# A change to a kernel

A Trainium2 kernel in Tile. Each change is traced through the code before it is run; then its result is given, and at the end why.

## The inputs

From the reference program:

~~~python
D_MODEL = 1024
BATCH = 1
SEQ = 512
DEPTH = 1
ATTN_HEADS = 8
ATTN_HEAD_DIM = 64
ATTN_V_DIM = 2 * ATTN_HEAD_DIM
Q_BLOCK = 128
NUM_BUCKETS = 32
MAX_DISTANCE = 128
SSM_EXPAND = 2
SSM_D_INNER = SSM_EXPAND * D_MODEL
SSM_HEAD_DIM = 64
SSM_HEADS = SSM_D_INNER // SSM_HEAD_DIM
SSM_GROUPS = 4
SSM_HEADS_PER_GROUP = SSM_HEADS // SSM_GROUPS
SSM_STATE = 128
SSM_CONV = 4
SSM_CHUNK = 128
D_FF = 2816
FFN_CONV = 3
RMS_EPS = 1e-6
SUBLN_EPS = 1e-5
Q_COLS = ATTN_HEADS * 2 * ATTN_HEAD_DIM
K_COLS = ATTN_HEADS * 2 * ATTN_HEAD_DIM
V_COLS = ATTN_HEADS * ATTN_V_DIM
Z_COLS = SSM_D_INNER
BC_COLS = SSM_GROUPS * SSM_STATE
XBC_COLS = SSM_D_INNER + 2 * BC_COLS
DT_COLS = SSM_HEADS
GATE_COLS = 2 * D_MODEL
IN_COLS = Q_COLS + K_COLS + V_COLS + Z_COLS + XBC_COLS + DT_COLS + GATE_COLS
kernel_name = "hybrid_diffattn_mamba2_gated_convffn"
~~~

The reference program's inputs, by name, type and shape:

~~~text
x: float32 [1, 512, 1024]
rel_bias: float32 [32, 8]
norm_mix_g: float32 [1, 1024]
w_in: float32 [1, 1024, 10272]
q_norm_g: float32 [1, 64]
k_norm_g: float32 [1, 64]
lambda_q1: float32 [1, 64]
lambda_k1: float32 [1, 64]
lambda_q2: float32 [1, 64]
lambda_k2: float32 [1, 64]
attn_subln_g: float32 [1, 128]
conv_ssm_w: float32 [1, 4, 3072]
conv_ssm_b: float32 [1, 3072]
dt_bias: float32 [1, 32]
a_log: float32 [1, 32]
d_skip: float32 [1, 32]
ssm_norm_g: float32 [1, 2048]
w_proj_attn: float32 [1, 1024, 1024]
w_proj_ssm: float32 [1, 2048, 1024]
w_out: float32 [1, 1024, 1024]
norm_ffn_g: float32 [1, 1024]
w_up: float32 [1, 1024, 5632]
conv_ffn_w: float32 [1, 3, 5632]
conv_ffn_b: float32 [1, 5632]
w_down: float32 [1, 2816, 1024]
~~~

## The kernel

This version passes the check below.

~~~python
import math
from contextlib import ExitStack
import numpy as np
import concourse.bass as bass
import concourse.tile as tile
from concourse import mybir
from concourse._compat import with_exitstack
F32 = mybir.dt.float32
F32R = mybir.dt.float32r
I32 = mybir.dt.int32
AF = mybir.ActivationFunctionType
ALU = mybir.AluOpType
AX = mybir.AxisListType
PSUM = bass.MemoryType.PSUM
DRAM = bass.MemoryType.DRAM
P = 128
S = 512
D = 1024
NK = 8
NCH = 4
NG = 4
HPG = 8
NH = 8
DFF_T = 22
NEG = -1.0e30
LAM_INIT = 0.8 - 0.6 * math.exp(-0.3 * 0)
C_G1 = 0
C_CW = C_G1 + 8
C_CB = C_CW + 96
C_G2 = C_CB + 24
C_FW = C_G2 + 8
C_FB = C_FW + 132
C_SG = C_FB + 44
C_QG = C_SG + 1
C_KG = C_QG + 1
C_N = C_KG + 1
class Weights:
    def __init__(self, tc, ctx, ws, ahead):
        self.nc, self.tc, self.ws, self.ahead = tc.nc, tc, ws, ahead
        self.raw = ctx.enter_context(tc.tile_pool(name="wraw", bufs=3))
        self.parts = ctx.enter_context(tc.tile_pool(name="wparts", bufs=4))
        self.at = 0
        self.ready = []
        self.pool_units = frozenset(range(63, 81))
    def load(self, ahead=None):
        nc = self.nc
        with self.tc.high_priority(offset=ahead or self.ahead):
            raw = self.raw.tile([P, 1024], F32, name="wr")
            nc.sync.dma_start(out=raw, in_=self.ws[self.at])
            hi = self.parts.tile([P, 1024], F32R, name="wh")
            nc.scalar.copy(out=hi, in_=raw)
            lo = self.parts.tile([P, 1024], F32R, name="wl")
            eng = nc.gpsimd if self.at in self.pool_units else nc.vector
            eng.tensor_sub(out=lo, in0=raw, in1=hi.bitcast(F32))
        self.at += 1
        self.ready.append((hi, lo))
    def next(self):
        if not self.ready:
            self.load()
        return self.ready.pop(0)
@with_exitstack
def block_kernel(ctx, tc, xt, ws, cols, heads, lams, dskip, ssmg, relb, ident_d, ut_d, onehot_d, mline_d, out):
    nc = tc.nc
    V, A, G, T = nc.vector, nc.scalar, nc.gpsimd, nc.tensor
    const = ctx.enter_context(tc.tile_pool(name="const", bufs=1))
    small = ctx.enter_context(tc.tile_pool(name="small", bufs=4))
    dram = ctx.enter_context(tc.tile_pool(name="scratch", bufs=1, space=DRAM))
    mm = ctx.enter_context(tc.tile_pool(name="mm", bufs=3, space=PSUM))
    tpp = ctx.enter_context(tc.tile_pool(name="tpp", bufs=2, space=PSUM))
    sm_ctx = ExitStack()
    sm = sm_ctx.enter_context(tc.tile_pool(name="sm", bufs=3, space=PSUM, reuse_waits="tile"))
    def cst(name, shape, src):
        t = const.tile(shape, F32, name=name)
        nc.sync.dma_start(out=t, in_=src)
        return t
    def rsqrt(v, out_t, n, scale=None):
        it = small.tile([P, 16], I32, name="rsi")[:, :n]
        y = small.tile([P, 16], F32, name="rsy")[:, :n]
        t = small.tile([P, 16], F32, name="rst")[:, :n]
        V.tensor_scalar(out=it, in0=v.bitcast(I32), scalar1=1, scalar2=None, op0=ALU.logical_shift_right)
        V.tensor_scalar(out=y.bitcast(I32), in0=it, scalar1=-1, scalar2=0x5F3759DF, op0=ALU.mult, op1=ALU.add)
        for step in range(3):
            V.scalar_tensor_tensor(out=t, in0=y, scalar=-0.5, in1=y, op0=ALU.mult, op1=ALU.mult)
            V.tensor_mul(out=t, in0=t, in1=v)
            V.scalar_tensor_tensor(out=out_t if step == 2 else y, in0=t, scalar=1.5, in1=y, op0=ALU.add, op1=ALU.mult)
    ident = const.tile([P, P], F32, name="ident")
    ones = const.tile([P, P], F32, name="ones")
    pc = const.tile([P, C_N], F32, name="pc")
    W = Weights(tc, ctx, ws, 600)
    xg_ctx = ExitStack()
    xg_pool = xg_ctx.enter_context(tc.tile_pool(name="xg", bufs=1))
    xH = [xg_pool.tile([P, S], F32R, name=f"xH{k}") for k in range(NK)]
    xL = [xg_pool.tile([P, S], F32R, name=f"xL{k}") for k in range(NK)]
    V.memset(ones, 1.0)
    def row_scale(sqs, n, col, bc, pool, alt):
        ps = [(alt if t < 2 else tpp).tile([P, S], F32, name="sm" if t < 2 else "tp") for t in range(4)]
        for k, sq in enumerate(sqs):
            for t in range(4):
                T.matmul(ps[t][:, 0:1], lhsT=sq(t), rhs=ones[:, 0:1], start=(k == 0), stop=(k == n - 1))
        v = small.tile([P, 4], F32, name="rsv")
        for t in range(4):
            V.tensor_scalar(out=v[:, t:t + 1], in0=ps[t][:, 0:1], scalar1=1.0 / D, scalar2=1e-6, op0=ALU.mult, op1=ALU.add)
        rsqrt(v, col, 4)
        pb = tpp.tile([P, S], F32, name="tp")
        dg = pool.tile([P, 4, P], F32, name="diag")
        for t in range(4):
            V.tensor_scalar(out=dg[:, t], in0=ident, scalar1=col[:, t:t + 1], scalar2=None, op0=ALU.mult)
            T.matmul(pb[:, t * P:(t + 1) * P], lhsT=ones, rhs=dg[:, t], start=True, stop=True)
        A.copy(out=bc, in_=pb)
    r_col = const.tile([P, 4], F32, name="r_col")
    rh_col = const.tile([P, 4], F32, name="rh_col")
    r_bc = const.tile([P, S], F32, name="r_bc")
    mid_ctx = ExitStack()
    with tc.tile_pool(name="x0", bufs=1, side="right", reuse_waits="tile") as x0:
        with tc.high_priority(offset=100000):
            nc.sync.dma_start(out=pc, in_=cols)
            xa = [x0.tile([P, 2, S], F32, name=f"x{k}") for k in range(NK // 2)]
            for k in range(NK // 2):
                nc.sync.dma_start(out=xa[k], in_=xt[:, 2 * k:2 * k + 2])
                if k == 1:
                    W.load(100000)
            nc.sync.dma_start(out=ident, in_=ident_d)
            def squares():
                for k in range(NK):
                    xk = xa[k // 2][:, k % 2]
                    g1 = pc[:, C_G1 + k:C_G1 + k + 1]
                    A.activation(out=xH[k], in_=xk, func=AF.Identity, scale=g1, bias=0.0)
                    V.scalar_tensor_tensor(out=xL[k], in0=xk, scalar=g1, in1=xH[k].bitcast(F32),
                                           op0=ALU.mult, op1=ALU.subtract)
                    sq = x0.tile([P, S], F32, name="sq", bufs=4)
                    if k == 7:
                        V.tensor_mul(out=sq, in0=xk, in1=xk)
                    elif k % 2:
                        G.tensor_mul(out=sq, in0=xk, in1=xk)
                    else:
                        A.activation(out=sq, in_=xk, func=AF.Square)
                    if k == 0:
                        tot = sq
                    else:
                        V.tensor_add(out=tot, in0=tot, in1=sq)
                yield lambda t: tot[:, t * P:(t + 1) * P]
            row_scale(squares(), 1, r_col, r_bc, x0, sm)
    V.tensor_scalar(out=rh_col, in0=r_col, scalar1=0.5, scalar2=None, op0=ALU.mult)
    ut = cst("ut", [P, P], ut_d)
    hd = cst("hd", [32, 2], heads)
    dsk = cst("dsk", [P, 32], dskip.partition_broadcast(P))
    hw = const.tile([P, 120], F32, name="hw")
    V.tensor_scalar(out=hw, in0=pc[:, C_CW:C_CW + 120], scalar1=0.5, scalar2=None, op0=ALU.mult)
    def ctile(get, n, rH, rL):
        ps = mm.tile([P, S], F32, name="mm")
        for k in range(n):
            h, l = get(k)
            T.matmul(ps, lhsT=h, rhs=rH(k), start=(k == 0), stop=False)
            T.matmul(ps, lhsT=h, rhs=rL(k), start=False, stop=False)
            T.matmul(ps, lhsT=l, rhs=rH(k), start=False, stop=(k == n - 1))
        return ps
    def in_ctile():
        h, l = W.next()
        return ctile(lambda k: (h[:, k * P:(k + 1) * P], l[:, k * P:(k + 1) * P]), NK,
                     lambda k: xH[k], lambda k: xL[k])
    def in_block(done):
        u = [W.next() for _ in range(2)]
        for t in range(4):
            ps = mm.tile([P, S], F32, name="mm")[:, :256]
            for k in range(NK):
                h, l = (w[:, (k % 4) * 256:(k % 4 + 1) * 256] for w in u[k // 4])
                sl = slice(t * P, (t + 1) * P)
                T.matmul(ps, lhsT=xH[k][:, sl], rhs=h, start=(k == 0), stop=False)
                T.matmul(ps, lhsT=xH[k][:, sl], rhs=l, start=False, stop=False)
                T.matmul(ps, lhsT=xL[k][:, sl], rhs=h, start=False, stop=(k == NK - 1))
            done(t, ps)
    qcol = const.tile([P, 4, NCH, 32], F32, name="qcol")
    etot = const.tile([P, 32, NCH], F32, name="etot")
    cum_d = dram.tile([NG, NCH, HPG, P], F32, name="cum_d")
    etot_d = dram.tile([32, NCH], F32, name="etot_d")
    line_d = dram.tile([NH, 384], F32, name="line_d")
    ps_dt = in_ctile()
    with tc.tile_pool(name="dtp", bufs=1, side="right", reuse_waits="tile") as dp:
        def rt(name):
            return dp.tile([32, S], F32, name=name)
        nega = dp.tile([32, 1], F32, name="nega")
        tmp, ab, e, u, dtr, cum, ecum = (rt(n) for n in ("tmp", "ab", "e", "u", "dtr", "cum", "ecum"))
        V.tensor_mul(out=tmp, in0=ps_dt[0:32, :], in1=r_bc[0:32, :])
        A.activation(out=ab, in_=tmp, func=AF.Abs, bias=hd[:, 0:1], scale=1.0)
        A.activation(out=e, in_=ab, func=AF.Exp, scale=-1.0)
        V.tensor_scalar(out=u, in0=e, scalar1=1.0, scalar2=None, op0=ALU.add)
        A.activation(out=ab, in_=u, func=AF.Ln)
        V.scalar_tensor_tensor(out=u, in0=u, scalar=-1.0, in1=e, op0=ALU.add, op1=ALU.subtract)
        V.tensor_scalar(out=tmp, in0=tmp, scalar1=hd[:, 0:1], scalar2=0.0, op0=ALU.add, op1=ALU.max)
        V.tensor_sub(out=tmp, in0=tmp, in1=u)
        V.tensor_add(out=dtr, in0=tmp, in1=ab)
        A.activation(out=nega, in_=hd[:, 1:2], func=AF.Exp)
        adt, dtw = e, ab
        V.tensor_scalar(out=adt, in0=dtr, scalar1=nega[:, 0:1], scalar2=-1.0, op0=ALU.mult, op1=ALU.mult)
        for c in range(NCH):
            sl = slice(c * P, (c + 1) * P)
            V.tensor_tensor_scan(out=cum[:, sl], data0=ones[0:32, :], data1=adt[:, sl], initial=0.0,
                                 op0=ALU.mult, op1=ALU.add)
        for g in range(NG):
            nc.sync.dma_start(out=cum_d[g].rearrange("c h l -> h c l"),
                              in_=cum[g * HPG:(g + 1) * HPG, :].rearrange("h (c l) -> h c l", c=NCH))
        A.activation(out=ecum, in_=cum, func=AF.Exp)
        for c in range(NCH):
            sl = slice(c * P, (c + 1) * P)
            A.activation(out=dtw[:, sl], in_=cum[:, sl], func=AF.Exp, scale=-1.0, bias=cum[:, c * P + P - 1:c * P + P])
        V.tensor_mul(out=dtw, in0=dtw, in1=dtr)
        nc.sync.dma_start(out=etot_d, in_=ecum.rearrange("h (c l) -> h c l", c=NCH)[:, :, P - 1])
        nc.sync.dma_start(out=etot, in_=etot_d.partition_broadcast(P))
        pq = sm.tile([P, S], F32, name="sm")
        for i, src in enumerate((dtr, cum, ecum, dtw)):
            for c in range(NCH):
                o = (i * NCH + c) * 32
                T.transpose(out=pq[:, o:o + 32], in_=src[:, c * P:(c + 1) * P], identity=ident[0:32, 0:32])
        A.copy(out=qcol.rearrange("p a c h -> p (a c h)"), in_=pq)
    accp = mid_ctx.enter_context(tc.tile_pool(name="accp", bufs=1, side="right", reuse_waits="tile"))
    acc = [accp.tile([P, S], F32, name=f"acc{c}") for c in range(8)]
    c01 = const.tile([P, 2], F32, name="c01")
    gqk = const.tile([P, 1], F32, name="gqk")
    def att_consts(bp):
        rb = bp.tile([32, 2 * NH], F32, name="xc", bufs=3)
        nc.sync.dma_start(out=rb[:, :NH], in_=relb)
        nc.sync.dma_start(out=rb[:, NH:], in_=relb[31].partition_broadcast(32))
        oh = bp.tile([32, 384], F32, name="xdt")
        nc.sync.dma_start(out=oh, in_=onehot_d)
        ml = bp.tile([NH, 384], F32, name="xw")
        nc.sync.dma_start(out=ml, in_=mline_d)
        V.tensor_sub(out=rb[:, :NH], in0=rb[:, :NH], in1=rb[:, NH:])
        pl = sm.tile([P, S], F32, name="sm")
        T.matmul(pl[0:NH, 0:384], lhsT=rb[:, :NH], rhs=oh, start=True, stop=True)
        V.tensor_add(out=ml, in0=ml, in1=pl[0:NH, 0:384])
        nc.sync.dma_start(out=line_d, in_=ml)
        lm = bp.tile([P, 4, 64], F32, name="t1")
        nc.sync.dma_start(out=lm, in_=lams.partition_broadcast(P))
        lp = bp.tile([P, 2, 64], F32, name="y")
        V.tensor_mul(out=lp, in0=lm[:, 0::2, :], in1=lm[:, 1::2, :])
        ls = small.tile([P, 2], F32, name="ls")
        V.tensor_reduce(out=ls, in_=lp, axis=AX.X, op=ALU.add)
        A.activation(out=ls, in_=ls, func=AF.Exp)
        V.memset(c01[:, 0:1], 1.0)
        V.scalar_tensor_tensor(out=c01[:, 1:2], in0=ls[:, 1:2], scalar=-LAM_INIT, in1=ls[:, 0:1],
                               op0=ALU.add, op1=ALU.subtract)
        V.scalar_tensor_tensor(out=gqk, in0=pc[:, C_QG:C_QG + 1], scalar=0.125, in1=pc[:, C_KG:C_KG + 1],
                               op0=ALU.mult, op1=ALU.mult)
    ssd_ctx = ExitStack()
    sp = ssd_ctx.enter_context(tc.tile_pool(name="ssd", bufs=2, side="right", reuse_waits="tile"))
    def bch(colt, q, c, g):
        return colt[:, q, c, g * HPG:(g + 1) * HPG].unsqueeze(2).to_broadcast([P, HPG, 64])
    def conv_tile(ct, dst):
        ps = in_ctile()
        raw = sp.tile([P, S + 3], F32, name="raw")
        G.memset(raw[:, 0:3], 0.0)
        V.tensor_mul(out=raw[:, 3:], in0=ps, in1=r_bc)
        w = [hw[:, ct * 4 + j:ct * 4 + j + 1] for j in range(4)]
        A.activation(out=dst, in_=raw[:, 3:], func=AF.Identity, scale=w[3], bias=hw[:, 96 + ct:97 + ct])
        for j in (2, 1, 0):
            V.scalar_tensor_tensor(out=dst, in0=raw[:, j:j + S], scalar=w[j], in1=dst, op0=ALU.mult, op1=ALU.add)
        A.activation(out=raw[:, 0:S], in_=dst, func=AF.Tanh)
        V.scalar_tensor_tensor(out=dst, in0=raw[:, 0:S], scalar=1.0, in1=dst, op0=ALU.add, op1=ALU.mult)
    def ssd_in(g):
        st = {}
        todo = []
        def to_tokens(src, dst):
            tp = mm.tile([P, S], F32, name="mm")
            for c in range(NCH):
                T.transpose(out=tp[:, c * P:(c + 1) * P], in_=src[:, c * P:(c + 1) * P], identity=ident)
            for c in range(NCH):
                A.copy(out=dst(c), in_=tp[:, c * P:(c + 1) * P])
        def later(n):
            while len(todo) > n:
                to_tokens(*todo.pop(0))
        st["B"] = sp.tile([P, S], F32, name="Bc")
        conv_tile(16 + g, st["B"])
        st["C"] = sp.tile([P, S], F32, name="Cc")
        conv_tile(20 + g, st["C"])
        st["Bt"] = sp.tile([P, NCH, P], F32, name="Bt")
        todo.append((st["B"], lambda c: st["Bt"][:, c]))
        st["x"] = [sp.tile([P, S], F32, name="xtok", bufs=6) for _ in range(NCH)]
        for j in range(4):
            xc = sp.tile([P, S], F32, name="xc", bufs=3)
            conv_tile(4 * g + j, xc)
            later(1)
            todo.append((xc, lambda c, j=j: st["x"][c][:, j * P:(j + 1) * P]))
        st["z"] = [sp.tile([P, S], F32, name="sz", bufs=5) for _ in range(4)]
        for b in range(2):
            def done(t, ps):
                zs = st["z"][t][:, b * 256:(b + 1) * 256]
                zt = sp.tile([P, 256], F32, name="zt")
                A.activation(out=zs, in_=ps, func=AF.Copy, scale=rh_col[:, t:t + 1])
                A.activation(out=zt, in_=ps, func=AF.Tanh, scale=rh_col[:, t:t + 1])
                V.scalar_tensor_tensor(out=zs, in0=zt, scalar=1.0, in1=zs, op0=ALU.add, op1=ALU.mult)
                if b == 0 and t in (1, 3):
                    later(1 if t == 1 else 0)
            in_block(done)
        st["gb"] = sp.tile([P, S], F32, name="gb")
        nc.sync.dma_start(out=st["gb"], in_=ssmg[g].partition_broadcast(P))
        return st
    def ssd_core(g, st):
        yH = sp.tile([P, 4, S], F32R, name="yH", bufs=1)
        yL = sp.tile([P, 4, S], F32R, name="yL", bufs=1)
        h3 = lambda t: t.rearrange("p (h d) -> p h d", h=HPG)
        def pre(c):
            cs = slice(c * P, (c + 1) * P)
            xk = st["x"][c]
            dec = sp.tile([P, HPG, P], F32, name="dec", bufs=3)
            nc.sync.dma_start(out=dec, in_=cum_d[g, c].partition_broadcast(P))
            for h in range(HPG):
                A.activation(out=dec[:, h], in_=dec[:, h], func=AF.Relu, scale=-1.0,
                             bias=qcol[:, 1, c, g * HPG + h:g * HPG + h + 1])
            A.activation(out=dec, in_=dec, func=AF.Exp, scale=-1.0)
            pcb = sm.tile([P, S], F32, name="sm")[:, :P]
            T.matmul(pcb, lhsT=st["B"][:, cs], rhs=st["C"][:, cs], start=True, stop=True)
            cb = sp.tile([P, P], F32, name="cb")
            V.tensor_mul(out=cb, in0=pcb, in1=ut)
            V.tensor_mul(out=dec, in0=dec, in1=cb.unsqueeze(1).to_broadcast([P, HPG, P]))
            xdt = sp.tile([P, S], F32, name="xdt")
            V.tensor_mul(out=h3(xdt), in0=h3(xk), in1=bch(qcol, 0, c, g))
            xw = None
            if c < NCH - 1:
                xw = sp.tile([P, S], F32, name="xw")
                G.tensor_mul(out=h3(xw), in0=h3(xk), in1=bch(qcol, 3, c, g))
            t1 = sp.tile([P, S], F32, name="t1")
            G.tensor_mul(out=h3(t1), in0=h3(xk),
                         in1=dsk[:, g * HPG:(g + 1) * HPG].unsqueeze(2).to_broadcast([P, HPG, 64]))
            return dec, xdt, xw, t1
        def flip(cs, y):
            tp = tpp.tile([P, S], F32, name="tp")
            for j in range(4):
                T.transpose(out=tp[:, j * P:(j + 1) * P], in_=y[:, j * P:(j + 1) * P], identity=ident)
            tp3 = tp.rearrange("p (j l) -> p j l", j=4)
            A.copy(out=yH[:, :, cs], in_=tp3)
            V.tensor_sub(out=yL[:, :, cs], in0=tp3, in1=yH[:, :, cs].bitcast(F32))
        late = []
        state = None
        nxt = pre(0)
        for c in range(NCH):
            cs = slice(c * P, (c + 1) * P)
            dec, xdt, xw, t1 = nxt
            if c > 0:
                yo = sm.tile([P, S], F32, name="sm")
                T.matmul(yo, lhsT=st["C"][:, cs], rhs=state, start=True, stop=True)
                t2 = sp.tile([P, S], F32, name="t2", bufs=1)
                V.tensor_mul(out=h3(t2), in0=h3(yo), in1=bch(qcol, 2, c, g))
                G.tensor_add(out=t1, in0=t1, in1=t2)
            if c < NCH - 1:
                pst = sm.tile([P, S], F32, name="sm")
                T.matmul(pst, lhsT=st["Bt"][:, c], rhs=xw, start=True, stop=True)
                ns = sp.tile([P, S], F32, name="state")
                if c == 0:
                    A.copy(out=ns, in_=pst)
                else:
                    G.tensor_mul(out=h3(ns), in0=h3(state),
                                 in1=etot[:, g * HPG:(g + 1) * HPG, c:c + 1].to_broadcast([P, HPG, 64]))
                    V.tensor_add(out=ns, in0=ns, in1=pst)
                state = ns
                nxt = pre(c + 1)
            yd = sm.tile([P, S], F32, name="sm")
            for h in range(HPG):
                T.matmul(yd[:, h * 64:(h + 1) * 64], lhsT=dec[:, h], rhs=xdt[:, h * 64:(h + 1) * 64],
                         start=True, stop=True)
            y = sp.tile([P, S], F32, name="y")
            V.tensor_add(out=y, in0=t1, in1=yd)
            G.tensor_mul(out=y, in0=y, in1=st["z"][c])
            ss = small.tile([P, 1], F32, name="ss")
            A.activation(out=t1, in_=y, func=AF.Square, accum_out=ss)
            v = small.tile([P, 1], F32, name="ssv")
            V.tensor_scalar(out=v, in0=ss, scalar1=1.0 / S, scalar2=1e-5, op0=ALU.mult, op1=ALU.add)
            rs = small.tile([P, 1], F32, name="ssr")
            rsqrt(v, rs, 1)
            V.scalar_tensor_tensor(out=y, in0=y, scalar=rs[:, 0:1], in1=st["gb"], op0=ALU.mult, op1=ALU.mult)
            late.append((cs, y))
            if len(late) > 1:
                flip(*late.pop(0))
        flip(*late.pop(0))
        return yH, yL
    def ssd_proj(g, yH, yL):
        for q in range(4):
            h, l = W.next()
            for i in range(2):
                c = 2 * q + i
                ps = ctile(lambda k: (h[:, (i * 4 + k) * P:(i * 4 + k + 1) * P], l[:, (i * 4 + k) * P:(i * 4 + k + 1) * P]),
                           4, lambda k: yH[:, k, :], lambda k: yL[:, k, :])
                if g == 0:
                    A.copy(out=acc[c], in_=ps)
                else:
                    V.tensor_add(out=acc[c], in0=acc[c], in1=ps)
    st = ssd_in(0)
    prev = None
    for g in range(NG):
        ys = ssd_core(g, st)
        if prev is not None:
            ssd_proj(g - 1, *prev)
        prev = ys
        if g + 1 < NG:
            st = ssd_in(g + 1)
    att_consts(sp)
    ssd_proj(NG - 1, *prev)
    ssd_ctx.close()
    ya_pool = mid_ctx.enter_context(tc.tile_pool(name="ya", bufs=1, side="right", reuse_waits="tile"))
    yaH = [ya_pool.tile([P, S], F32R, name=f"yaH{h}") for h in range(NH)]
    yaL = [ya_pool.tile([P, S], F32R, name=f"yaL{h}") for h in range(NH)]
    gp = mid_ctx.enter_context(tc.tile_pool(name="gt", bufs=1, side="right", reuse_waits="tile"))
    att_ctx = ExitStack()
    ap = att_ctx.enter_context(tc.tile_pool(name="att", bufs=2, side="right", reuse_waits="tile"))
    def att_in():
        st = {}
        for nm in ("q", "k"):
            raw = ap.tile([P, 4, 4, 64], F32, name="qk", bufs=4)
            ss = ap.tile([P, 16], F32, name="qkss")
            def done(t, ps):
                A.copy(out=raw[:, t].rearrange("p a d -> p (a d)"), in_=ps)
                sq = ap.tile([P, 4, 64], F32, name="qksq")
                A.activation(out=sq.rearrange("p a d -> p (a d)"), in_=ps, func=AF.Square, scale=r_col[:, t:t + 1])
                V.tensor_reduce(out=ss[:, t * 4:(t + 1) * 4], in_=sq, axis=AX.X, op=ALU.add)
            in_block(done)
            v = small.tile([P, 16], F32, name="qkv")
            V.tensor_scalar(out=v, in0=ss, scalar1=1.0 / 64, scalar2=1e-6, op0=ALU.mult, op1=ALU.add)
            rr = small.tile([P, 16], F32, name="qkr")
            rsqrt(v, rr, 16)
            V.tensor_mul(out=rr.rearrange("p (t a) -> p t a", t=4), in0=rr.rearrange("p (t a) -> p t a", t=4),
                         in1=r_col.unsqueeze(2).to_broadcast([P, 4, 4]))
            G.tensor_mul(out=raw.rearrange("p t a d -> p (t a) d"), in0=raw.rearrange("p t a d -> p (t a) d"),
                         in1=rr.unsqueeze(2).to_broadcast([P, 16, 64]))
            st[nm] = raw
        vt = ap.tile([P, 4, 256], F32, name="vt")
        def done(t, ps):
            A.activation(out=vt[:, t], in_=ps, func=AF.Copy, scale=r_col[:, t:t + 1])
        in_block(done)
        st["v"] = vt
        return st
    pending = []
    def drain(n):
        while len(pending) > n:
            pending.pop(0)()
    def att_head(h, st):
        hh = h % 2
        vt = st["v"]
        tps = []
        for nm in ("q", "k"):
            tp = tpp.tile([P, S], F32, name="tp")
            for t in range(4):
                T.transpose(out=tp[:, t * P:(t + 1) * P],
                            in_=st[nm][:, t, 2 * hh:2 * hh + 2, :].rearrange("p a d -> p (a d)"), identity=ident)
            tps.append(tp)
        tq, tk = tps
        qL = ap.tile([P, S], F32R, name="qL", bufs=1)
        qq, ks = [], []
        for m in range(2):
            a, b = slice(m * 64, m * 64 + 64), slice(64 - m * 64, 128 - m * 64)
            q2 = ap.tile([P, S], F32R, name=f"qq{m}")
            A.copy(out=q2[a], in_=tq[a])
            A.copy(out=q2[b], in_=tq[a])
            V.tensor_sub(out=qL[a], in0=tq[a], in1=q2[a].bitcast(F32))
            qq.append(q2)
        for m in range(2):
            a, b = slice(m * 64, m * 64 + 64), slice(64 - m * 64, 128 - m * 64)
            k2 = ap.tile([P, S], F32R, name=f"ks{m}")
            A.activation(out=k2[a], in_=tk[a], func=AF.Copy, scale=gqk[a, 0:1])
            V.scalar_tensor_tensor(out=k2[b], in0=tk[a], scalar=gqk[a, 0:1], in1=k2[a].bitcast(F32),
                                   op0=ALU.mult, op1=ALU.subtract)
            ks.append(k2)
        hold = {}
        b0 = ap.tile([P, 256], F32, name="b0", bufs=1)
        nc.sync.dma_start(out=b0, in_=bass.AP(tensor=line_d.tensor, offset=line_d.offset + 384 * h, ap=[[1, P], [1, 256]]))
        bias = ap.tile([P, 256], F32, name="bias")
        G.tensor_copy(out=bias, in_=bass.AP(tensor=b0.tensor, offset=b0.offset + 255, ap=[list(b0.ap[0]), [-1, 256]]))
        def values(i, a):
            n = (i + 1) * P
            if i == 0:
                hold["po"] = pop.tile([P, S], F32, name="po")
            po = hold["po"]
            tp = tpp.tile([P, S], F32, name="tp")
            for b in range(i + 1):
                T.transpose(out=tp[:, b * P:(b + 1) * P], in_=a[:, b * P:(b + 1) * P], identity=ident)
            aT = ap.tile([P, S], F32, name="aT")
            A.copy(out=aT[:, :n], in_=tp[:, :n])
            for b in range(i + 1):
                T.matmul(po[:, i * P:(i + 1) * P], lhsT=aT[:, b * P:(b + 1) * P], rhs=vt[:, b, hh * P:(hh + 1) * P],
                         start=(b == 0), stop=(b == i))
            if i == 3:
                norm(po)
        def norm(po):
            o = ap.tile([P, 4, P], F32, name="o", bufs=1)
            sq = ap.tile([P, 4, P], F32, name="osq", bufs=1)
            A.activation(out=sq.rearrange("p a d -> p (a d)"), in_=po, func=AF.Square)
            v = small.tile([P, 4], F32, name="ov")
            V.tensor_reduce(out=v, in_=sq, axis=AX.X, op=ALU.add)
            V.tensor_scalar(out=v, in0=v, scalar1=1.0 / P, scalar2=1e-5, op0=ALU.mult, op1=ALU.add)
            rr = small.tile([P, 4], F32, name="orr")
            rsqrt(v, rr, 4)
            V.tensor_scalar(out=rr, in0=rr, scalar1=1.0 - LAM_INIT, scalar2=None, op0=ALU.mult)
            V.tensor_mul(out=o, in0=po.rearrange("p (a d) -> p a d", a=4), in1=rr.unsqueeze(2).to_broadcast([P, 4, P]))
            pending.append(lambda: finish(o))
        def finish(o):
            tp = tpp.tile([P, S], F32, name="tp")
            for t in range(4):
                T.transpose(out=tp[:, t * P:(t + 1) * P], in_=o[:, t], identity=ident)
            sg = pc[:, C_SG:C_SG + 1]
            A.activation(out=yaH[h], in_=tp, func=AF.Copy, scale=sg)
            V.scalar_tensor_tensor(out=yaL[h], in0=tp, scalar=sg, in1=yaH[h].bitcast(F32),
                                   op0=ALU.mult, op1=ALU.subtract)
        for i in range(4):
            n = (i + 1) * P
            nb = min(n, 256)
            pr, nm, ss = [], small.tile([P, 2], F32, name="nm"), small.tile([P, 2], F32, name="es")
            for m in range(2):
                lg = lgp.tile([P, S], F32, name="lg")
                a = slice(m * 64, m * 64 + 64)
                T.matmul(lg[:, :n], lhsT=qq[m][:, i * P:(i + 1) * P], rhs=ks[m][:, :n], start=True, stop=False)
                T.matmul(lg[:, :n], lhsT=qL[a, i * P:(i + 1) * P], rhs=ks[m][a, :n], start=False, stop=True)
                V.tensor_add(out=lg[:, n - nb:n], in0=lg[:, n - nb:n], in1=bias[:, 256 - nb:256])
                V.tensor_reduce(out=nm[:, m:m + 1], in_=lg[:, :n], axis=AX.X, op=ALU.max, negate=True)
                p_ = ap.tile([P, S], F32, name="p", bufs=5)
                A.activation(out=p_[:, :n], in_=lg[:, :n], func=AF.Exp, bias=nm[:, m:m + 1], accum_out=ss[:, m:m + 1])
                pr.append(p_)
            V.reciprocal(out=ss, in_=ss)
            V.tensor_mul(out=ss, in0=ss, in1=c01)
            A.activation(out=pr[1][:, :n], in_=pr[1][:, :n], func=AF.Copy, scale=ss[:, 1:2])
            V.scalar_tensor_tensor(out=pr[0][:, :n], in0=pr[0][:, :n], scalar=ss[:, 0:1], in1=pr[1][:, :n],
                                   op0=ALU.mult, op1=ALU.add)
            drain(1)
            pending.append(lambda i=i, a=pr[0]: values(i, a))
    sm_ctx.close()
    ps_ctx = ExitStack()
    lgp = ps_ctx.enter_context(tc.tile_pool(name="lgp", bufs=2, space=PSUM, reuse_waits="tile"))
    pop = ps_ctx.enter_context(tc.tile_pool(name="pop", bufs=1, space=PSUM, reuse_waits="tile"))
    st = att_in()
    for p_ in range(4):
        att_head(2 * p_, st)
        nst = att_in() if p_ < 3 else None
        att_head(2 * p_ + 1, st)
        st = nst
    drain(0)
    ps_ctx.close()
    att_ctx.close()
    mix_ctx = ExitStack()
    mp = mix_ctx.enter_context(tc.tile_pool(name="mixp", bufs=1, reuse_waits="tile"))
    mH = [mp.tile([P, S], F32R, name=f"mH{c}") for c in range(8)]
    mL = [mp.tile([P, S], F32R, name=f"mL{c}") for c in range(8)]
    if True:
        for c in range(8):
            ps = in_ctile()
            gt = gp.tile([P, S], F32, name="gt", bufs=2)
            V.tensor_mul(out=gt, in0=ps, in1=r_bc)
            A.activation(out=gt, in_=gt, func=AF.Tanh, scale=0.5)
            V.scalar_tensor_tensor(out=acc[c], in0=gt, scalar=1.0, in1=acc[c], op0=ALU.add, op1=ALU.mult)
        for c in range(8):
            ps = in_ctile()
            gt = gp.tile([P, S], F32, name="gt", bufs=2)
            V.tensor_mul(out=gt, in0=ps, in1=r_bc)
            A.activation(out=gt, in_=gt, func=AF.Tanh, scale=0.5)
            h, l = W.next()
            pa = ctile(lambda k: (h[:, k * P:(k + 1) * P], l[:, k * P:(k + 1) * P]), NK,
                       lambda k: yaH[k], lambda k: yaL[k])
            m = gp.tile([P, S], F32, name="m")
            V.scalar_tensor_tensor(out=m, in0=gt, scalar=1.0, in1=pa, op0=ALU.add, op1=ALU.mult)
            V.tensor_add(out=m, in0=m, in1=acc[c])
            A.activation(out=mH[c], in_=m, func=AF.Copy, scale=0.5)
            V.scalar_tensor_tensor(out=mL[c], in0=m, scalar=0.5, in1=mH[c].bitcast(F32),
                                   op0=ALU.mult, op1=ALU.subtract)
    mid_ctx.close()
    x1p = ctx.enter_context(tc.tile_pool(name="x1p", bufs=1, side="right", reuse_waits="tile"))
    x1 = [x1p.tile([P, S], F32, name=f"x1{c}") for c in range(8)]
    hH = [x1p.tile([P, S], F32R, name=f"hH{c}") for c in range(8)]
    hL = [x1p.tile([P, S], F32R, name=f"hL{c}") for c in range(8)]
    r2_col = const.tile([P, 4], F32, name="r2_col")
    r2_bc = const.tile([P, S], F32, name="r2_bc")
    with tc.tile_pool(name="rsp", bufs=2, space=PSUM, reuse_waits="tile") as rsp, tc.tile_pool(name="wo", bufs=2, side="right", reuse_waits="tile") as op:
        ssq = op.tile([P, S], F32, name="ssq2", bufs=1)
        def squares():
            for c in range(8):
                h, l = W.next()
                ps = ctile(lambda k: (h[:, k * P:(k + 1) * P], l[:, k * P:(k + 1) * P]), NK,
                           lambda k: mH[k], lambda k: mL[k])
                xk = op.tile([P, S], F32, name="xr")
                nc.sync.dma_start(out=xk, in_=xt[:, c])
                V.tensor_add(out=x1[c], in0=xk, in1=ps)
                g2 = pc[:, C_G2 + c:C_G2 + c + 1]
                A.activation(out=hH[c], in_=x1[c], func=AF.Copy, scale=g2)
                V.scalar_tensor_tensor(out=hL[c], in0=x1[c], scalar=g2, in1=hH[c].bitcast(F32),
                                       op0=ALU.mult, op1=ALU.subtract)
                sq = op.tile([P, S], F32, name="sq2", bufs=3)
                A.activation(out=sq, in_=x1[c], func=AF.Square)
                if c > 0:
                    G.tensor_add(out=ssq, in0=prev, in1=sq)
                prev = ssq if c > 0 else sq
            yield lambda t: ssq[:, t * P:(t + 1) * P]
        row_scale(squares(), 1, r2_col, r2_bc, op, rsp)
    mix_ctx.close()
    xg_ctx.close()
    fp = ctx.enter_context(tc.tile_pool(name="ffa", bufs=1, reuse_waits="tile"))
    aH = [fp.tile([P, S], F32R, name=f"aH{i}") for i in range(DFF_T)]
    aL = [fp.tile([P, S], F32R, name=f"aL{i}") for i in range(DFF_T)]
    ft = ctx.enter_context(tc.tile_pool(name="fft", bufs=2, side="right", reuse_waits="tile"))
    def up_tile(ct, dst):
        h, l = W.next()
        ps = ctile(lambda k: (h[:, k * P:(k + 1) * P], l[:, k * P:(k + 1) * P]), NK, lambda k: hH[k], lambda k: hL[k])
        raw = ft.tile([P, S + 2], F32, name="uraw")
        G.memset(raw[:, 0:2], 0.0)
        V.tensor_mul(out=raw[:, 2:], in0=ps, in1=r2_bc)
        w = [pc[:, C_FW + ct * 3 + j:C_FW + ct * 3 + j + 1] for j in range(3)]
        A.activation(out=dst, in_=raw[:, 2:], func=AF.Identity, scale=w[2], bias=pc[:, C_FB + ct:C_FB + ct + 1])
        for j in (1, 0):
            V.scalar_tensor_tensor(out=dst, in0=raw[:, j:j + S], scalar=w[j], in1=dst, op0=ALU.mult, op1=ALU.add)
    for i in range(DFF_T):
        ug = ft.tile([P, S], F32, name="ug")
        up_tile(i, ug)
        A.activation(out=ug, in_=ug, func=AF.Silu)
        uv = ft.tile([P, S], F32, name="uv")
        up_tile(DFF_T + i, uv)
        V.tensor_mul(out=uv, in0=uv, in1=ug)
        A.copy(out=aH[i], in_=uv)
        V.tensor_sub(out=aL[i], in0=uv, in1=aH[i].bitcast(F32))
    units = {}
    for c in range(8):
        def get(k):
            b = c * DFF_T + k
            if b // 8 not in units:
                units[b // 8] = W.next()
            return tuple(w[:, (b % 8) * P:(b % 8 + 1) * P] for w in units[b // 8])
        ps = ctile(get, DFF_T, lambda k: aH[k], lambda k: aL[k])
        V.tensor_add(out=x1[c], in0=x1[c], in1=ps)
        nc.sync.dma_start(out=out[c], in_=x1[c])
def _buckets():
    n = np.arange(-127, 257)
    nf = np.maximum(n, 1).astype(np.float32)
    large = 16 + (np.log(nf / np.float32(16)) / np.float32(math.log(8.0)) * np.float32(16)).astype(np.int32)
    b = np.where(n < 16, np.maximum(n, 0), np.minimum(large, 31))
    onehot = ((np.arange(32)[:, None] == b[None, :]) & (n >= 0)[None, :]).astype(np.float32)
    mline = np.broadcast_to(np.where(n < 0, NEG, 0.0).astype(np.float32), (NH, 384))
    return onehot, np.ascontiguousarray(mline)
def kernel(x, rel_bias, norm_mix_g, w_in, q_norm_g, k_norm_g, lambda_q1, lambda_k1, lambda_q2, lambda_k2,
           attn_subln_g, conv_ssm_w, conv_ssm_b, dt_bias, a_log, d_skip, ssm_norm_g, w_proj_attn, w_proj_ssm,
           w_out, norm_ffn_g, w_up, conv_ffn_w, conv_ffn_b, w_down):
    import concourse.bacc as _bacc
    from concourse.bass_utils import run_bass_kernel_spmd as _run
    def ctiles(w):
        k, c = w.shape
        return w.reshape(k // P, P, c // P, P).transpose(2, 1, 0, 3)
    def chan(w):
        return ctiles(w).reshape(-1, P, 1024)
    def tok(w):
        return w.reshape(2, 4, P, -1, 256).transpose(3, 0, 2, 1, 4).reshape(-1, P, 1024)
    (x, norm_mix_g, w_in, q_norm_g, k_norm_g, lambda_q1, lambda_k1, lambda_q2, lambda_k2, attn_subln_g, conv_ssm_w,
     conv_ssm_b, dt_bias, a_log, d_skip, ssm_norm_g, w_proj_attn, w_proj_ssm, w_out, norm_ffn_g, w_up, conv_ffn_w,
     conv_ffn_b, w_down) = (np.asarray(t)[0] for t in (
         x, norm_mix_g, w_in, q_norm_g, k_norm_g, lambda_q1, lambda_k1, lambda_q2, lambda_k2, attn_subln_g,
         conv_ssm_w, conv_ssm_b, dt_bias, a_log, d_skip, ssm_norm_g, w_proj_attn, w_proj_ssm, w_out, norm_ffn_g,
         w_up, conv_ffn_w, conv_ffn_b, w_down))
    q_, k_, v_ = (tok(w_in[:, i * 1024:(i + 1) * 1024]) for i in range(3))
    z_ = tok(w_in[:, 3072:5120])
    xbc = chan(w_in[:, 5120:8192])
    wdt = np.zeros((D, P), np.float32)
    wdt[:, :32] = w_in[:, 8192:8224]
    gate = chan(w_in[:, 8224:])
    pa, wo, up = chan(w_proj_attn), chan(w_out), chan(w_up)
    pssm = w_proj_ssm.reshape(4, 4, P, 4, 2, P).transpose(0, 3, 2, 4, 1, 5).reshape(4, 4, P, 1024)
    dn = ctiles(w_down).transpose(0, 2, 1, 3).reshape(22, 8, P, P).transpose(0, 2, 1, 3).reshape(22, P, 1024)
    def ssd_in(g):
        return [xbc[16 + g:17 + g], xbc[20 + g:21 + g], xbc[4 * g:4 * g + 4], z_[4 * g:4 * g + 4]]
    order = [chan(wdt)] + ssd_in(0)
    for g in range(4):
        if g > 0:
            order.append(pssm[g - 1])
        if g < 3:
            order += ssd_in(g + 1)
    order.append(pssm[3])
    for p_ in range(4):
        order += [q_[2 * p_:2 * p_ + 2], k_[2 * p_:2 * p_ + 2], v_[2 * p_:2 * p_ + 2]]
    order.append(gate[8:])
    for c in range(8):
        order += [gate[c:c + 1], pa[c:c + 1]]
    order.append(wo)
    for i in range(DFF_T):
        order += [up[i:i + 1], up[DFF_T + i:DFF_T + i + 1]]
    order.append(dn)
    ws = np.concatenate(order)
    def colsof(v):
        return v.reshape(-1, P).T
    cols = np.concatenate([
        colsof(norm_mix_g),
        conv_ssm_w.T.reshape(24, P, 4).transpose(1, 0, 2).reshape(P, 96), colsof(conv_ssm_b),
        colsof(norm_ffn_g),
        conv_ffn_w.T.reshape(44, P, 3).transpose(1, 0, 2).reshape(P, 132), colsof(conv_ffn_b),
        colsof(attn_subln_g), colsof(np.tile(q_norm_g, 2)), colsof(np.tile(k_norm_g, 2))], axis=1)
    onehot, mline = _buckets()
    arrays = {
        "in_xt": x.T.reshape(NK, P, S).transpose(1, 0, 2),
        "in_ws": ws,
        "in_cols": cols,
        "in_heads": np.stack([dt_bias, a_log], axis=1),
        "in_lams": np.stack([lambda_q1, lambda_k1, lambda_q2, lambda_k2]),
        "in_dskip": d_skip,
        "in_ssmg": ssm_norm_g.reshape(4, S),
        "in_relb": np.asarray(rel_bias),
        "in_ident": np.eye(P, dtype=np.float32),
        "in_ut": np.triu(np.ones((P, P), np.float32)),
        "in_onehot": onehot,
        "in_mline": mline,
    }
    arrays = {n: np.ascontiguousarray(a) for n, a in arrays.items()}
    nc = _bacc.Bacc("TRN2", target_bir_lowering=False, num_devices=1)
    args = [nc.dram_tensor(n, a.shape, mybir.dt.from_np(a.dtype), kind="ExternalInput").ap() for n, a in arrays.items()]
    args.append(nc.dram_tensor("out_y", (8, P, S), F32, kind="ExternalOutput").ap())
    with tile.TileContext(nc) as tc:
        block_kernel(tc, *args)
    r = _run(nc, [arrays], core_ids=[0])
    y = r.results[0]["out_y"].reshape(D, S).T
    return np.ascontiguousarray(y)[None]
~~~

## The check

Each version is built for the chip and then run in the instruction-level simulator with its race detector on. The run must end, and the outputs must be finite and agree with the reference within bounds. A version can fail by a data race, a semaphore race, a deadlock, NaN or inf, wrong values, a read of memory that it has not written, or a refusal by the build. The simulator fills memory that was never written with NaN and refuses most reads of bytes that still belong to an earlier tile. Tile gives a tile its slot at its first write; tiles of one tag take their slots in the order in which the code first writes them, while other ready work may be reordered; a deadlock over slots is found when the kernel is built.

## Change 1, to the kernel above

~~~diff
--- before.py
+++ after.py
@@ -23,6 +23,7 @@
 NH = 8
 DFF_T = 22
 NEG = -1.0e30
+AVLAG, PREP_AT = 2, 3
 LAM_INIT = 0.8 - 0.6 * math.exp(-0.3 * 0)
 C_G1 = 0
 C_CW = C_G1 + 8
@@ -92,6 +93,9 @@
     xH = [xg_pool.tile([P, S], F32R, name=f"xH{k}") for k in range(NK)]
     xL = [xg_pool.tile([P, S], F32R, name=f"xL{k}") for k in range(NK)]
     V.memset(ones, 1.0)
+    warm = tpp.tile([P, S], F32, name="tp")
+    for i in range(14):
+        T.matmul(warm[:, 0:P], lhsT=ones, rhs=ones, start=True, stop=True)
     def row_scale(sqs, n, col, bc, pool, alt):
         ps = [(alt if t < 2 else tpp).tile([P, S], F32, name="sm" if t < 2 else "tp") for t in range(4)]
         for k, sq in enumerate(sqs):
@@ -127,10 +131,10 @@
                     A.activation(out=xH[k], in_=xk, func=AF.Identity, scale=g1, bias=0.0)
                     V.scalar_tensor_tensor(out=xL[k], in0=xk, scalar=g1, in1=xH[k].bitcast(F32),
                                            op0=ALU.mult, op1=ALU.subtract)
+                for k in range(NK):
+                    xk = xa[k // 2][:, k % 2]
                     sq = x0.tile([P, S], F32, name="sq", bufs=4)
-                    if k == 7:
-                        V.tensor_mul(out=sq, in0=xk, in1=xk)
-                    elif k % 2:
+                    if k % 4 == 3:
                         G.tensor_mul(out=sq, in0=xk, in1=xk)
                     else:
                         A.activation(out=sq, in_=xk, func=AF.Square)
@@ -408,7 +412,7 @@
             ss = ap.tile([P, 16], F32, name="qkss")
             def done(t, ps):
                 A.copy(out=raw[:, t].rearrange("p a d -> p (a d)"), in_=ps)
-                sq = ap.tile([P, 4, 64], F32, name="qksq")
+                sq = ap.tile([P, 4, 64], F32, name="qksq", bufs=1)
                 A.activation(out=sq.rearrange("p a d -> p (a d)"), in_=ps, func=AF.Square, scale=r_col[:, t:t + 1])
                 V.tensor_reduce(out=ss[:, t * 4:(t + 1) * 4], in_=sq, axis=AX.X, op=ALU.add)
             in_block(done)
@@ -427,13 +431,17 @@
         in_block(done)
         st["v"] = vt
         return st
-    pending = []
+    pending, late = [], []
     def drain(n):
         while len(pending) > n:
-            pending.pop(0)()
-    def att_head(h, st):
+            f = pending.pop(0)
+            ready = late[:]
+            late.clear()
+            f()
+            for r in ready:
+                r()
+    def att_prep(h, st):
         hh = h % 2
-        vt = st["v"]
         tps = []
         for nm in ("q", "k"):
             tp = tpp.tile([P, S], F32, name="tp")
@@ -442,7 +450,7 @@
                             in_=st[nm][:, t, 2 * hh:2 * hh + 2, :].rearrange("p a d -> p (a d)"), identity=ident)
             tps.append(tp)
         tq, tk = tps
-        qL = ap.tile([P, S], F32R, name="qL", bufs=1)
+        qL = ap.tile([P, S], F32R, name="qL")
         qq, ks = [], []
         for m in range(2):
             a, b = slice(m * 64, m * 64 + 64), slice(64 - m * 64, 128 - m * 64)
@@ -458,21 +466,27 @@
             V.scalar_tensor_tensor(out=k2[b], in0=tk[a], scalar=gqk[a, 0:1], in1=k2[a].bitcast(F32),
                                    op0=ALU.mult, op1=ALU.subtract)
             ks.append(k2)
-        hold = {}
         b0 = ap.tile([P, 256], F32, name="b0", bufs=1)
         nc.sync.dma_start(out=b0, in_=bass.AP(tensor=line_d.tensor, offset=line_d.offset + 384 * h, ap=[[1, P], [1, 256]]))
         bias = ap.tile([P, 256], F32, name="bias")
         G.tensor_copy(out=bias, in_=bass.AP(tensor=b0.tensor, offset=b0.offset + 255, ap=[list(b0.ap[0]), [-1, 256]]))
+        return qq, qL, ks, bias, st["v"]
+    def att_head(h, prep, after):
+        hh = h % 2
+        qq, qL, ks, bias, vt = prep
+        hold = {}
         def values(i, a):
             n = (i + 1) * P
-            if i == 0:
-                hold["po"] = pop.tile([P, S], F32, name="po")
-            po = hold["po"]
             tp = tpp.tile([P, S], F32, name="tp")
             for b in range(i + 1):
                 T.transpose(out=tp[:, b * P:(b + 1) * P], in_=a[:, b * P:(b + 1) * P], identity=ident)
             aT = ap.tile([P, S], F32, name="aT")
             A.copy(out=aT[:, :n], in_=tp[:, :n])
+            late.append(lambda: product(i, aT))
+        def product(i, aT):
+            if i == 0:
+                hold["po"] = pop.tile([P, S], F32, name="po")
+            po = hold["po"]
             for b in range(i + 1):
                 T.matmul(po[:, i * P:(i + 1) * P], lhsT=aT[:, b * P:(b + 1) * P], rhs=vt[:, b, hh * P:(hh + 1) * P],
                          start=(b == 0), stop=(b == i))
@@ -480,10 +494,10 @@
                 norm(po)
         def norm(po):
             o = ap.tile([P, 4, P], F32, name="o", bufs=1)
-            sq = ap.tile([P, 4, P], F32, name="osq", bufs=1)
-            A.activation(out=sq.rearrange("p a d -> p (a d)"), in_=po, func=AF.Square)
+            sq = ap.tile([P, P], F32, name="osq", bufs=1)
             v = small.tile([P, 4], F32, name="ov")
-            V.tensor_reduce(out=v, in_=sq, axis=AX.X, op=ALU.add)
+            for t in range(4):
+                A.activation(out=sq, in_=po[:, t * P:(t + 1) * P], func=AF.Square, accum_out=v[:, t:t + 1])
             V.tensor_scalar(out=v, in0=v, scalar1=1.0 / P, scalar2=1e-5, op0=ALU.mult, op1=ALU.add)
             rr = small.tile([P, 4], F32, name="orr")
             rsqrt(v, rr, 4)
@@ -502,34 +516,47 @@
             n = (i + 1) * P
             nb = min(n, 256)
             pr, nm, ss = [], small.tile([P, 2], F32, name="nm"), small.tile([P, 2], F32, name="es")
-            for m in range(2):
-                lg = lgp.tile([P, S], F32, name="lg")
-                a = slice(m * 64, m * 64 + 64)
-                T.matmul(lg[:, :n], lhsT=qq[m][:, i * P:(i + 1) * P], rhs=ks[m][:, :n], start=True, stop=False)
-                T.matmul(lg[:, :n], lhsT=qL[a, i * P:(i + 1) * P], rhs=ks[m][a, :n], start=False, stop=True)
-                V.tensor_add(out=lg[:, n - nb:n], in0=lg[:, n - nb:n], in1=bias[:, 256 - nb:256])
-                V.tensor_reduce(out=nm[:, m:m + 1], in_=lg[:, :n], axis=AX.X, op=ALU.max, negate=True)
-                p_ = ap.tile([P, S], F32, name="p", bufs=5)
-                A.activation(out=p_[:, :n], in_=lg[:, :n], func=AF.Exp, bias=nm[:, m:m + 1], accum_out=ss[:, m:m + 1])
-                pr.append(p_)
+            per = 2 if i < 2 else 1
+            for m0 in range(0, 2, per):
+                lgs = lgp.tile([P, S], F32, name="lg")
+                lg = lgs.rearrange("p (m k) -> p m k", m=per)
+                for m in range(m0, m0 + per):
+                    a = slice(m * 64, m * 64 + 64)
+                    o = lg[:, m - m0, :n]
+                    T.matmul(o, lhsT=qq[m][:, i * P:(i + 1) * P], rhs=ks[m][:, :n], start=True, stop=False)
+                    T.matmul(o, lhsT=qL[a, i * P:(i + 1) * P], rhs=ks[m][a, :n], start=False, stop=True)
+                V.tensor_add(out=lg[:, :, n - nb:n], in0=lg[:, :, n - nb:n],
+                             in1=bias[:, 256 - nb:256].unsqueeze(1).to_broadcast([P, per, nb]))
+                V.tensor_reduce(out=nm[:, m0:m0 + per], in_=lg[:, :, :n], axis=AX.X, op=ALU.max, negate=True)
+                for m in range(m0, m0 + per):
+                    p_ = ap.tile([P, S], F32, name="p", bufs=5)
+                    A.activation(out=p_[:, :n], in_=lg[:, m - m0, :n], func=AF.Exp, bias=nm[:, m:m + 1],
+                                 accum_out=ss[:, m:m + 1])
+                    pr.append(p_)
             V.reciprocal(out=ss, in_=ss)
             V.tensor_mul(out=ss, in0=ss, in1=c01)
             A.activation(out=pr[1][:, :n], in_=pr[1][:, :n], func=AF.Copy, scale=ss[:, 1:2])
             V.scalar_tensor_tensor(out=pr[0][:, :n], in0=pr[0][:, :n], scalar=ss[:, 0:1], in1=pr[1][:, :n],
                                    op0=ALU.mult, op1=ALU.add)
-            drain(1)
+            drain(AVLAG)
             pending.append(lambda i=i, a=pr[0]: values(i, a))
+            if i == PREP_AT:
+                nxt = after()
+        return nxt
     sm_ctx.close()
     ps_ctx = ExitStack()
     lgp = ps_ctx.enter_context(tc.tile_pool(name="lgp", bufs=2, space=PSUM, reuse_waits="tile"))
     pop = ps_ctx.enter_context(tc.tile_pool(name="pop", bufs=1, space=PSUM, reuse_waits="tile"))
     st = att_in()
+    prep = att_prep(0, st)
     for p_ in range(4):
-        att_head(2 * p_, st)
-        nst = att_in() if p_ < 3 else None
-        att_head(2 * p_ + 1, st)
-        st = nst
+        prep = att_head(2 * p_, prep, lambda: att_prep(2 * p_ + 1, st))
+        st = att_in() if p_ < 3 else None
+        prep = att_head(2 * p_ + 1, prep, lambda: att_prep(2 * p_ + 2, st) if p_ < 3 else None)
     drain(0)
+    while late:
+        late.pop(0)()
+        drain(0)
     ps_ctx.close()
     att_ctx.close()
     mix_ctx = ExitStack()
~~~

### Trace

1. The hunks in order.
- Constants `AVLAG, PREP_AT = 2, 3`.
- `warm`: one `tp` tile in PSUM, 14 matmuls of `ones` into columns 0:128.
- `squares`: the square loop is split off; GpSimd for k = 3, 7, ScalarE otherwise; tag `sq`, bufs 4.
- `qksq` goes to bufs 1.
- `drain` gains the list `late`; `att_prep` is cut out of `att_head`.
- `qL` goes from bufs 1 to the pool's 2.
- `values` is split; `product` is deferred; tags `aT` (2), `po` (1), `vt` (2).
- `norm`: `osq` shrinks to [P, P]; four Square activations with `accum_out=v[:, t:t + 1]`.
- Logits: for i < 2 both maps share one `lg` bank; `drain(AVLAG)`; tag `p`, bufs 5.
- The driver calls `att_prep` from inside the previous head, then drains `late`.

2. `warm` and `squares`. `ones` is written by `V.memset(ones, 1.0)` on the line before; both operands are fp32 SBUF and the output is 128 columns of one bank. Nothing reads `warm`, so its slot frees after matmul 14; `ps[2]`, `ps[3]` take the two `tp` slots afterwards. In `squares`, `tot` holds one `sq` slot; each later `sq` is freed by `V.tensor_add(out=tot, in0=tot, in1=sq)`, which needs only that `sq`. Three slots rotate with no cycle.

3. Shared logit bank. With `per = 2`, `lg` is [P, 2, 256]; n is 128 or 256 and fits. Does map 1's `start=True` spoil map 0? The Trainium skill, page "PSUM — Partial Sum Buffer", states that a first matmul clears bits and not data, and that matmuls complete in program order. Map 0's two matmuls both precede map 1's start, so its sum is complete. The `qL[a]` matmul of map 1 uses rows 64:128, that of map 0 rows 0:64. The same page warns of writes from different row tiles into one bank; between them stands the full 128-row `qq[1]` matmul, and the columns differ. This stays a small risk. `nb` equals n for i < 2; the broadcast is [P, 2, nb] and the reduce gives [P, 2] into `nm[:, 0:2]`. For i = 2, 3, `per = 1` and the view is [P, 1, 512]. Shapes agree.

4. The queues by hand. A0 and B0 name `pr[0]` and `pr[1]` of i = 0; `drain(2)` pops only when three entries are pending.
- Head 0, i = 0, 1, 2: pending grows to v0, v1, v2; nothing is popped.
- i = 3: v0 runs; late = [p0]; v3 is appended; `att_prep(1)`; then `att_in()`.
- Head 1, i = 0: v1, then p0. i = 1: v2, p1. i = 2: v3, p2. i = 3: v0', then p3, whose `norm` appends `finish`.
- Pending is then v1', v2', fin0, v3'.

5. Tag `p`, five slots. An A tile lives until the transposes of its `values`; a B tile until the `scalar_tensor_tensor` of its own trip. First writes: A0, B0, A1, B1, A2 fill five. B2 needs B0's slot, free already. At i = 3 the live tiles are A0, A1, A2, plus A3 and B3: exactly five, provided any free slot can be taken. Tile assigns from a free pool at first write, and `tot` in the passing code already outlives seven later tiles of a four-slot tag, though it is the count that decides here. Head 1, i = 0: A1, A2, A3 live (v0 done), plus two: five. Head 2, i = 0: pending v1', v2', fin0, v3' holds three A tiles, plus two: five. `drain(2)` pops v1' (with p0') and v2' (with p1'), leaving fin0, v3', and v0'' is appended. i = 1: two A live plus two; fin0 is popped, with p2'. i = 2: pending v3', v0'', v1'': three plus two. i = 3: v0'', v1'', v2'' plus two. The peak never passes five.

6. Tag `aT`, two slots. An `aT` lives until its `product`. At i = 1 of head 2, late = [p2'] runs after fin0. At i = 2, v3' runs with `ready` empty; late = [p3']. At i = 3, v0'' writes its `aT` with only aT3' live, then p3' runs. In each pop at most one older `aT` is live when `f()` writes a new one, since `ready` takes all of `late`. Two suffice.

7. `po` and `o`, one slot each. `po` of head 1 is first written in p0', after p3 and `norm` of head 0 have issued all its reads. `o` of head 0 is written at head 1, i = 3 and read by fin0 at head 2, i = 1; `o` of head 1 is written at head 2, i = 3. From head 2 on the pattern repeats: pending after each head is v1, v2, fin, v3. The four `product` groups share the `po` bank one after another, in the order 0, 1, 2, 3, each complete before the next `start`.

8. `vt`, two slots. Pair 0's `vt` is last read in p3' at head 2, i = 3. Pair 1's is written after head 0, pair 2's in `att_in()` after head 2, later in the code than p3'. Tag `qk`, four slots: pair 0's raws are last read in `att_prep(1)`, before `att_in()` of pair 1. `qq0`, `qq1`, `ks0`, `ks1`, `qL`, `bias`: head h+1's are written after head h's last logits, with two slots each. Tag `tp`: `tq`, `tk` take both slots and are read inside `att_prep`; earlier `tp` tiles have their readers directly behind them.

9. Closures. `lambda: att_prep(2 * p_ + 1, st)` is called inside `att_head`, before `st` is rebound. For p_ = 3, `st` is None for head 7, whose `after` returns None; head 7's `vt` came through `prep`. `p_` and `o` inside `att_head` are locals. `nxt` is set at i = 3. `product(i, aT)` binds the arguments of its own `values` call. `late` in `ssd_core` is a separate local.

10. The tail. After head 7 pending is v1, v2, fin6, v3, with late = [p0]. `drain(0)`: v1 with p0, v2 with p1, fin6 with p2, v3 with none; late = [p3]. `while late` runs p3, `norm` appends fin7, `drain(0)` runs it. All eight `yaH[h]`, `yaL[h]` are written before the gate loop reads them.

11. `norm`. Each activation writes one column of `v` through `accum_out`, four columns for the four-column read. The operand form, ScalarE reading fp32 PSUM with a [P, 1] accumulator, is legal on that engine. `sq` is only overwritten, in a tracked tile. The sum runs over 128 elements, matching `1.0 / P`. Space per partition: `qL` +2048, `qksq` −1024, `osq` −1536 bytes, net −512.

12. Weighing. No fault follows with certainty. The tightest resource is tag `p`, at five of five on most trips, closed by `drain(AVLAG)` popping before each append. The riskiest new access is the second map's group in the shared `lg` bank, closed by `start=False, stop=True` of map 0 preceding it in program order; a row-tile bank complaint is the remaining possibility. The forecast is a pass.

Verdict before the run: it passes the check (chance of passing: 80 in 100).

### Result

The version failed with a data race.

~~~text
PsumBankConflict: PSUM bank conflict (core 0): PE WRITE(lg_4697) and the earlier PE WRITE(lg_4697) both use PSUM bank 5, partitions 0-31, and nothing orders them: the earlier instruction is PE instruction #2427 and engine PE is only synchronized with PE instructions through #2399. PSUM collision: two Tensor Engine matmuls from different row tiles (stationary operands at SBUF partitions 0 and 64, tiling mode 64x128) write the same PSUM bank quadrant (partitions 0-127 and 0-127) without ordering. The PE array runs different row tiles of one tiling mode concurrently; on trn2 this is NRT error 1004 (PSUM_COLLISION) at 4 or more fp32 columns per matmul and silently wrong sums at 1-2 columns.
Prior Instruction I-4699 :  PE Matmult out=[dt.float32@lg_4697_set:[[512, 128], [1, 128]]] in=[dt.float32r@ks0_4685_set:[[512, 64], [1, 128]], dt.float32r@qL_4676_set:[[512, 64], [1, 128]]] start_tensor_calc=False stop_tensor_calc=True tile_size=(64, 128) tile_position=(0, 0) 
Current Instruction I-4701 :  PE Matmult out=[dt.float32@lg_4697_set+256:[[512, 128], [1, 128]]] in=[dt.float32r@ks1_4688_set+32768:[[512, 64], [1, 128]], dt.float32r@qL_4676_set+32768:[[512, 64], [1, 128]]] start_tensor_calc=False stop_tensor_calc=True tile_size=(64, 128) tile_position=(64, 0)  update:S[PE_49]+=17
~~~

## Trying a fix

Step 3 names the hazard but lets the full-row `qq[1]` matmul stand as order; the message rejects that. I-4699 is map 0's `qL[a]` matmul, rows 0:64, position (0, 0), columns 0:128 of `lg_4697`; I-4701 is map 1's, rows 64:128, position (64, 0), from element 256. Both write bank 5, and PE is synchronized only through #2399, before #2427. `per = 2` set this off by putting both row tiles into one bank. The bank can stay shared if each low-part product spans 128 rows: a `qL` per map, zero in its other half, against the whole `ks[m]`. Such a tile adds nothing from the low half of k. One slot per map keeps the space of the two present slots.

~~~diff
--- before.py
+++ after.py
@@ -451,6 +451,5 @@
             tps.append(tp)
         tq, tk = tps
-        qL = ap.tile([P, S], F32R, name="qL")
-        qq, ks = [], []
+        qq, qL, ks = [], [], []
         for m in range(2):
             a, b = slice(m * 64, m * 64 + 64), slice(64 - m * 64, 128 - m * 64)
@@ -458,5 +457,8 @@
             A.copy(out=q2[a], in_=tq[a])
             A.copy(out=q2[b], in_=tq[a])
-            V.tensor_sub(out=qL[a], in0=tq[a], in1=q2[a].bitcast(F32))
+            ql = ap.tile([P, S], F32R, name=f"qL{m}", bufs=1)
+            V.tensor_sub(out=ql[a], in0=tq[a], in1=q2[a].bitcast(F32))
+            V.tensor_sub(out=ql[b], in0=q2[b].bitcast(F32), in1=q2[b].bitcast(F32))
+            qL.append(ql)
             qq.append(q2)
         for m in range(2):
@@ -522,8 +524,7 @@
                 lg = lgs.rearrange("p (m k) -> p m k", m=per)
                 for m in range(m0, m0 + per):
-                    a = slice(m * 64, m * 64 + 64)
                     o = lg[:, m - m0, :n]
                     T.matmul(o, lhsT=qq[m][:, i * P:(i + 1) * P], rhs=ks[m][:, :n], start=True, stop=False)
-                    T.matmul(o, lhsT=qL[a, i * P:(i + 1) * P], rhs=ks[m][a, :n], start=False, stop=True)
+                    T.matmul(o, lhsT=qL[m][:, i * P:(i + 1) * P], rhs=ks[m][:, :n], start=False, stop=True)
                 V.tensor_add(out=lg[:, :, n - nb:n], in0=lg[:, :, n - nb:n],
                              in1=bias[:, 256 - nb:256].unsqueeze(1).to_broadcast([P, per, nb]))
~~~

Every logit matmul now uses all 128 rows, so no two row tiles meet in a bank. The zero half is an exact self-difference of finite values, so results should hold. Two tags of one 2048-byte slot replace one tag of two slots, leaving the total unchanged. Each slot waits for the previous head's last logits, which precede `att_prep` in the code, so a cycle looks unlikely. A separate fault hidden behind this one, over slots or ordering, is the main remaining risk. Chance of passing: 86 in 100.

The patched version passed the check.

The run confirms that full-row `qL[m]` products clear the conflict with `lgs` still shared; the patched version was not run on a chip. The patch cures the fault, since no logit matmul is a row tile any more. It gives up the change's second `qL` slot: the next head's low parts now wait for this head's last logits. The unequal need of i < 2 and i = 2, 3 was not tested apart.

## Why change 1 failed

The rule is in the Trainium skill, page "PSUM — Partial Sum Buffer": different row tiles must not write one bank at once, and software must synchronize them. Before the change, `lg = lgp.tile([P, S], F32, name="lg")` inside `for m in range(2)` gave each row tile its own bank. The sequence with a full-row matmul between the two has not been run on a chip.

The trace in hindsight. Step 3 reached the pair and dismissed it: "between them stands the full 128-row `qq[1]` matmul, and the columns differ. This stays a small risk." Neither ground closes it. The page cited there states that a different address in the same bank and quadrant still collides, and a matmul in between is no semaphore wait. Program order protects the accumulation bits; the step let it stand for separation in time as well. The printed code showed the fault: `a = slice(m * 64, m * 64 + 64)` gives start partitions 0 and 64, and `lgs` is allocated once for both maps when `per` is 2. Step 12 closed the access with `start=False, stop=True`, which answers only the accumulation question.

Step 4 also miscounts the queue: "Pending is then v1', v2', fin0, v3'" is false. At head 1, i = 3, `norm` appends `finish` inside `drain(2)`, so three entries are pending again and the `while` loop also pops v1' with p0'. Pending is then v2', fin0, v3', with late = [p1']. Steps 5, 7 and 10 carry this error. Head 2, i = 0 holds four `p` tiles, not five, and pops only v2'. Each later head ends with v2, fin, v3, and the tail starts from v2, fin6, v3 with late = [p1]. Their conclusions still hold: tag `p` peaks at five, two `aT` slots suffice, and all eight `finish` calls run. The patched version leaves these queues as they were.

To carry over. When a change packs several matmul outputs into one PSUM tile, compare the start partitions of their stationary operands: outputs from different row tiles of one tiling mode (here 0 and 64, mode 64x128) in the same PSUM bank quadrant have to be kept apart or ordered, for example by separate banks, a real wait or an explicit drain, or operands padded with zeros to the full 128 rows. Disjoint columns or another matmul between them do not count as ordering.
